# A change to a kernel

A Trainium2 kernel in raw Bass. Each change is traced through the code before it is run; then its result is given, and at the end why.

## The inputs

From the reference program:

~~~python
D_MODEL = 1024
BATCH = 1
SEQ = 256
DEPTH = 2
GRID_W = 64
CTX_LEN = 256
EPS = 1e-6
MIX_WIDTH = D_MODEL
FOURIER_WIDTH = MIX_WIDTH // 4
N_FOURIER_HEADS = 4
FOURIER_HEAD_DIM = FOURIER_WIDTH // N_FOURIER_HEADS
POOL_WIDTH = MIX_WIDTH // 4
POOL_WINDOWS = (2, 4, 8, 16)
POOL_GROUP_DIM = POOL_WIDTH // len(POOL_WINDOWS)
ATTN_WIDTH = MIX_WIDTH // 2
HEAD_DIM = 128
N_Q_HEADS = ATTN_WIDTH // HEAD_DIM
N_KV_HEADS = 2
Q_PER_KV = N_Q_HEADS // N_KV_HEADS
KV_WIDTH = N_KV_HEADS * HEAD_DIM
ROPE_HALF = HEAD_DIM // 2
ROPE_THETA = 10000.0
Q_BLOCK = 128
F_OFF = 0
P_OFF = F_OFF + FOURIER_WIDTH
Q_OFF = P_OFF + POOL_WIDTH
K_OFF = Q_OFF + ATTN_WIDTH
V_OFF = K_OFF + KV_WIDTH
IN_WIDTH = V_OFF + KV_WIDTH
N_EXPERTS = 16
EC_CAPACITY_FACTOR = 2
EXPERT_FF = D_MODEL
CHUNK = 64
D_RWKV = D_MODEL // 2
RWKV_HEAD = 64
RWKV_HEADS = D_RWKV // RWKV_HEAD
LORA_W = 64
LORA_A = 64
LORA_V = 32
LORA_G = 160
RWKV_GN_EPS = 64e-5
D_MLSTM = D_MODEL // 2
MLSTM_HEADS = 4
CONV_W = 4
def setup_inputs(seed=0):
    out = dict(first_inputs(seed))
    for name, value in second_inputs(seed + 1).items():
        if name != "x":
            out[name + "_2"] = value
    return out
def setup_inputs(seed=0):
    import zlib
    import numpy as np
    out = dict(_drawn_inputs(seed))
    spreads = {}
    factors = {'norm1_g': 6.621,
     'norm2_g': 4.078,
     'q_norm_g': 8.0,
     'k_norm_g': 8.0,
     'rw_w_up_2': 3.898,
     'rw_a0_2': 3.094,
     'rw_k_k_2': 197.382,
     'rw_gn_w_2': 58.832,
     'rw_gn_b_2': 129.879,
     'vres_bias_2': 200.0,
     'ml_conv_b_2': 8.0,
     'ml_i_bias_2': 200.0,
     'ml_norm_w_2': 52.93,
     'ffn1_norm_2': 8.0,
     'rw_k_a_2': 3.926,
     'rw_r_k_2': 4.021,
     'vres_down_2': 8.0,
     'vres_up_2': 8.0,
     'ffn2_norm_2': 8.0}
    for name, (base, spread) in spreads.items():
        noise = np.random.default_rng([zlib.crc32(name.encode()), seed]).standard_normal(out[name].shape)
        drawn = base * np.exp(spread * noise) if base else spread * noise
        out[name] = __import__('jax').numpy.asarray(drawn.astype(out[name].dtype))
    for name, factor in factors.items():
        out[name] = (out[name] * factor).astype(out[name].dtype)
    return out
~~~

## The kernel

This version passes the check below. Parts that the changes do not touch are left out, as marked.

~~~python
from contextlib import ExitStack
import numpy as np
import concourse.bass as bass
from concourse import mybir
F32 = mybir.dt.float32
ALU = mybir.AluOpType
ACT = mybir.ActivationFunctionType
AX = mybir.AxisListType
P = 128
D = 1024
KC = D // P
SEQ = 256
# ... lines 13 to 30 left out
CH = 64
# ... lines 32 to 36 left out
    def at(self, n):
        return self.base + n
# ... lines 39 to 50 left out
class Core:
    def __init__(self, nc, ctx):
# ... lines 53 to 117 left out
        self.beside = sig("branch_b_products")
        self.besideread = sig("branch_b_weighed")
# ... lines 120 to 130 left out
        self.tiles = []
# ... lines 132 to 135 left out
    def mark(self, ins, s):
        ins.then_inc(s.h, 1)
        s.count += 1
# ... lines 139 to 188 left out
class Norm:
    def __init__(self, K, X, H, sq, gain, source, eps=EPS):
        self.K, self.X, self.H, self.sq, self.gain, self.source, self.eps = K, X, H, sq, gain, source, eps
        self.sum, self.var, self.r = K.tmp[:, 0:SEQ], K.tmp[:, SEQ:2 * SEQ], K.tmp[:, 2 * SEQ:3 * SEQ]
    def refresh(self, v, c):
        K, x = self.K, self.X[:, c, :]
# ... lines 195 to 200 left out
        K = self.K
# ... lines 202 to 217 left out
        K = self.K
# ... lines 219 to 222 left out
        K, sq = self.K, self.sq
# ... lines 224 to 228 left out
    def tensor_mean(self, pe, bank):
        K = self.K
        pe.wait_ge(K.summed.h, K.summed.at(1))
        K.mark(pe.matmul(K.PS[:, bank, 0:SEQ], K.ones, self.sum, start=True, stop=True), K.mean)
    def vector_turn(self, v, st, bank):
        K = self.K
        v.wait_ge(K.mean.h, K.mean.at(1))
        st(v.tensor_scalar(self.var, K.PS[:, bank, 0:SEQ], 1.0 / D, self.eps, ALU.mult, ALU.add))
        K.mark(v.reciprocal(self.r, self.var), K.turned)
    def scalar_root(self, a_):
        K = self.K
# ... lines 240 to 248 left out
def unit_tensor(K, pe, n, bank):
    pe.wait_ge(K.dve.h, K.dve.at(1))
    K.mark(pe.matmul(K.PS[:, bank, 0:n], K.ones, K.tmp[:, 0:n], start=True, stop=True), K.pe)
def unit_vector(K, v, st, src, dst, n, bank):
# ... lines 253 to 258 left out
    st(v.tensor_scalar(K.tmp[:, 0:n], K.PS[:, bank, 0:n], 1.0 / D, EPS, ALU.mult, ALU.add))
# ... lines 260 to 262 left out
def ada_product(K, pe, sil, n, bank):
    w = K.slot(n).rearrange("p (k f) -> p k f", k=KC)
    for k in range(KC):
        q = 32 * (k % 4)
        m = pe.matmul(K.PS[q:q + 32, bank, :], sil[:, k, :], w[:, k, :], start=k < 4, stop=k >= 4,
                      skip_group_check=True, tile_position=(0, q))
    return m
def ada_pick(K, pe, rows, bank, at, first, last):
    for j in range(4):
        m = pe.matmul(K.PS[:, bank, at + 2 * j:at + 2 * j + 2], rows[:, j * P:(j + 1) * P], K.pick,
                      start=first and j == 0, stop=last and j == 3, skip_group_check=True)
    return m
def columns_of(K, bank, a, b):
    return K.PS[:, bank, a:b].rearrange("p (j s) -> p j s", s=2)
def opening_stage(K, sil, cT, R, H, rows, bias, ada, gain, ga, first):
    nc, n0, N = K.nc, K.eaten, 4
    one = 1 if first else 0
    with nc.Block() as block:
# ... lines 281 to 284 left out
        def _(a_):
# ... lines 286 to 290 left out
            unit_scalar_head(K, a_, R, H)
# ... lines 292 to 313 left out
        def _(v):
# ... lines 315 to 318 left out
            unit_vector(K, v, st, R, H, 512, 7)
# ... lines 320 to 325 left out
def heads_project_stage(K, H, n, ga, shift, sil, groups, loads, zero, x, sizes, gains, sq, turned, stat):
    nc, n0, tiles = K.nc, K.eaten, len(groups)
# ... lines 328 to 332 left out
    with nc.Block() as block:
# ... lines 334 to 337 left out
        for t, group in enumerate(groups):
# ... lines 339 to 356 left out
        def rotate(pe, h0, count):
            for j in range(count):
                pe.wait_ge(K.scaled.h, K.scaled.at(h0 + j + 1))
                m = pe.matmul(K.PS[:, ROTATED + j // 2, (j % 2) * SEQ:(j % 2 + 1) * SEQ], K.rotT, x[:, h0 + j, 0:SEQ],
                              start=j % 2 == 0, stop=j % 2 == 1, skip_group_check=True)
            K.mark(m, K.rotated)
        @block.tensor
        def _(pe):
            K.arrived(pe, n0)
            w = K.slot(n0).rearrange("p (k f) -> p k f", k=KC)
            for k in range(KC):
                pe.wait_ge(K.even.h, K.even.at(k + 1))
                pe.wait_ge(K.odd.h, K.odd.at(k + 1))
                for c, job in enumerate(groups[0]):
# ... lines 371 to 374 left out
            for t in range(1, tiles):
                K.arrived(pe, n0 + t)
                w = K.slot(n0 + t).rearrange("p (k f) -> p k f", k=KC)
                for job in groups[t]:
# ... lines 379 to 382 left out
                    elif job[0] == "p":
# ... lines 384 to 389 left out
                    if c == 8:
                        for i, (h, t_) in enumerate(cols):
                            if t_ == 0:
                                pe.wait_ge(K.squared.h, K.squared.at(h + 1))
                            m = pe.matmul(K.PS[:, SUMS, i:i + 1], sq[:, h, t_ * P:(t_ + 1) * P], K.ones[:, 0:1], start=i == 0,
                                          stop=i == nc_ - 1, skip_group_check=True)
# ... lines 396 to 401 left out
                    if c == 13:
                        pe.wait_ge(K.rooted.h, K.rooted.at(1))
                        for j in range(NKV):
                            for t_ in range(4):
                                i = nq + 4 * j + t_
                                m = pe.matmul(K.PS[:, SPREAD[j], t_ * P:(t_ + 1) * P], stat[:, i:i + 1].broadcast_to([P, P]), K.ident,
                                              start=t_ == 0, stop=t_ == 3, skip_group_check=True)
# ... lines 409 to 424 left out
        def _(v):
# ... lines 426 to 437 left out
            for c, job in enumerate(jobs):
# ... lines 439 to 441 left out
                elif job[0] == "t":
                    m = v.tensor_copy(job[4], K.PS[:, c % BANKS, 0:job[2]])
                elif job[0] == "a":
# ... lines 445 to 466 left out
def attention_stage(K, q, k, v_, jobs, prob, probT, stat, rms, mix, sil=None, rows=None, NA=0, sums=()):
# ... lines 468 to 472 left out
        at = h * (q.shape[2] // P) + qt
# ... lines 474 to 579 left out
def fourier_pool_stage(K, fp, pt, t0, W, scr, mix):
# ... lines 581 to 585 left out
    with nc.Block() as block:
        @block.tensor
        def _(pe):
            K.all_loaded(pe)
            for i in range(TT):
                for c in range(2):
                    m = pe.matmul(K.PS[:, i, c * 256:(c + 1) * 256], fp[:, c, t0 + i * P:t0 + (i + 1) * P],
                                  K.dft_d, start=c == 0, stop=c == 1, skip_group_check=True)
# ... lines 594 to 608 left out
            for c in range(2):
                m = pe.matmul(K.PS[:, 6, c * 256:(c + 1) * 256], W["pool"][:, c, :], Dp[:, c, :],
                              start=c == 0, stop=c == 1, skip_group_check=True)
            K.mark(m, K.pe)
            pe.wait_ge(K.dve.h, K.dve.at(3))
            for o in range(2):
                for c in range(2):
                    m = pe.matmul(K.PS[:, 7, o * 256:(o + 1) * 256], W["fourier"][:, c, o * P:(o + 1) * P], Y[:, c, :],
                                  start=o + c == 0, stop=o + c == 2, skip_group_check=True)
# ... lines 618 to 634 left out
def gather(pe, M, S, g, piece, bank):
    s, half = piece // 2, piece % 2
    for c in range(4):
        for t in range(TT):
            m = pe.matmul(bank[:, c * P:(c + 1) * P], M.Htm[:, s * TT + t, (4 * half + c) * P:(4 * half + c + 1) * P],
                          M.selr[g % 2][:, (t * S + s) * P:(t * S + s + 1) * P], start=c + t == 0, stop=c == 3 and t == TT - 1,
                          skip_group_check=True)
    return m
def expert_columns(M, g, piece, bank):
    s, half = piece // 2, piece % 2
    for c in range(4):
        yield (M.XS[g % 2][:, 4 * half + c, :, s * CAP:(s + 1) * CAP], bank[:, c * P:(c + 1) * P].rearrange("p (e c) -> p e c", c=CAP),
               4 * half + c, s)
# ... lines 648 to 659 left out
def mix_route_stage(K, mix, R, streams, ada, norm2, bias, sil, rows, wr, wr2, M):
# ... lines 661 to 675 left out
    with nc.Block() as block:
# ... lines 677 to 680 left out
        def _(pe):
            def side(c):
# ... lines 683 to 688 left out
                for t in range(nt):
                    pe.transpose(K.PS[:, 4 + c % 2, t * P:(t + 1) * P], R[:, c, t * P:(t + 1) * P], K.ident)
                for t in range(nt):
                    m = pe.matmul(LG[:, index(t) * NE:index(t) * NE + NE], R[:, c, t * P:(t + 1) * P], wr2[:, t // TT, c, :],
                                  start=c + t == 0, stop=c == KC - 1, skip_group_check=True)
                K.mark(m, K.turned)
            for c in range(KC):
# ... lines 696 to 704 left out
                if c == 0:
                    for k in range(KC):
                        m = pe.matmul(PR[0:2, 400:400 + NE], shift[:, k, :], wr[:, k, :], start=k == 0, stop=k == KC - 1,
                                      skip_group_check=True)
# ... lines 709 to 711 left out
                if c == 2:
                    pe.wait_ge(K.dve2.h, K.dve2.at(1))
                    for s in range(S):
                        pe.matmul(PR[:, 416 + s * NE:416 + s * NE + NE], K.ident[0:2, s:s + 1].broadcast_to([2, P]), low,
                                  start=s == 0, stop=True, skip_group_check=True)
# ... lines 717 to 721 left out
            for i in range(TT):
                m = pe.matmul(PR[0:S * NE, i * P:(i + 1) * P], aff[:, i * S * NE:(i + 1) * S * NE], K.ident, start=i == 0, stop=i == TT - 1,
                              skip_group_check=True)
# ... lines 725 to 766 left out
        def _(v):
# ... lines 768 to 774 left out
            for c in range(KC):
# ... lines 776 to 779 left out
                for s in range(S):
                    x = R[:, c, s * SEQ:(s + 1) * SEQ]
# ... lines 782 to 827 left out
def moe_stage(K, M, R, ga, shift, gate, streams, layer, loads):
    n0, S = K.eaten, streams
    hs, hT = M.hs, M.hT
# ... lines 831 to 848 left out
    with K.nc.Block() as block:
# ... lines 850 to 857 left out
        def _(pe):
# ... lines 859 to 870 left out
            def turn_hidden(e):
# ... lines 872 to 874 left out
                for c in range(KC):
                    m = pe.transpose(K.PS[:, TURNED, c * 64:c * 64 + S * CAP], hs[64:64 + S * CAP, c // 4, (c % 4) * P:(c % 4 + 1) * P],
# ... lines 877 to 895 left out
            for e in range(NE + 1):
# ... lines 897 to 914 left out
                for g, bank in turns(e):
                    if g >= 2:
                        pe.wait_ge(K.shared.h, K.shared.at(g - 1))
                    if bank == GIVEN:
# ... lines 919 to 921 left out
                    for j in range(S * TT):
                        s, t = j // TT, j % TT
                        m = pe.transpose(K.PS[:, bank, j * P:(j + 1) * P], M.Pg[g % 2][:, (t * S + s) * P:(t * S + s + 1) * P], K.ident)
                    K.mark(m, K.rooted)
                for g, p, bank in scatters(e):
# ... lines 927 to 930 left out
                    if p >= 2 and bank >= 6 and g < 3:
                        pe.wait_ge(K.added.h, K.added.at(added - 2))
                    elif p == 0:
                        pe.wait_ge(K.added.h, K.added.at(added))
                    s, c0 = p // 4, 2 * (p % 4)
                    for h in range(2):
                        m = pe.matmul(K.PS[:, bank, h * SEQ:(h + 1) * SEQ], M.Y[g % 2][:, s, (c0 + h) * P:(c0 + h + 1) * P],
                                      M.GT[g % 2][:, s * SEQ:(s + 1) * SEQ], start=h == 0, stop=h == 1, skip_group_check=True)
# ... lines 939 to 941 left out
        def _(a_):
# ... lines 943 to 946 left out
            def act_hidden(e):
                for hf in range(2):
                    a_.wait_ge(K.used.h, first(e) + 2 * hf + 2)
                    K.mark(a_.activation(hs[64:64 + S * CAP, hf, :], K.PS[0:S * CAP, hf, :], ACT.Silu), K.act)
# ... lines 951 to 968 left out
        def _(v):
            st = Steps(v, K.dve_order)
            def vector_hidden(e):
                for hf in range(2):
                    v.wait_ge(K.act.h, K.act.at(2 * e + hf + 1))
                    K.mark(v.tensor_tensor(hs[64:64 + S * CAP, hf, :], K.PS[64:64 + S * CAP, hf, :], hs[64:64 + S * CAP, hf, :], ALU.mult), K.dve)
# ... lines 975 to 980 left out
            for e in range(NE + 1):
# ... lines 982 to 985 left out
                for g, bank in turns(e):
                    v.wait_ge(K.rooted.h, K.rooted.at(g + 1))
                    K.mark(v.tensor_copy(M.GT[g % 2][:, 0:S * SEQ], K.PS[:, bank, 0:S * SEQ]), K.given)
                for g, p, bank in scatters(e):
# ... lines 990 to 994 left out
                    for h in range(2):
                        x = R[:, c0 + h, s * SEQ:(s + 1) * SEQ]
                        K.mark(v.scalar_tensor_tensor(out=x, in0=K.PS[:, bank, h * SEQ:(h + 1) * SEQ], scalar=gate[:, c0 + h, s:s + 1], in1=x,
# ... lines 998 to 1010 left out
    at, out = 0, {}
# ... lines 1012 to 1017 left out
CONST2, N_CONST2 = columns([("ident", P), ("ones", P), ("heads64", P), ("strict", CH), ("incl", CH), ("levelsT", 6 * CH),
                            ("eye2", CH), ("causal", TT * SEQ), ("keep", SEQ)])
VEC1, N_VEC1 = columns([("ada_b", 48), ("norm1", KC), ("norm2", KC), ("qg", 1), ("kg", 1), ("pool_scale", 2)])
def block1(K, T, second_block, layers=DEPTH):
    nc, A = K.nc, K.work
    R = K.R.rearrange("p (k t) -> p k t", k=KC)
# ... lines 1024 to 1027 left out
    K.ga2 = ga2
    for layer in range(layers):
# ... lines 1030 to 1056 left out
        opening_stage(K, sil, K.tmp[:, 0:16].rearrange("p (k s) -> p k s", k=KC), R, H, A[:, 0:2048], vc("ada_b"), ada, vc("norm1"), ga1,
                      layer == 0)
        row = [A[:, 9216 + 512 * i:9728 + 512 * i] for i in range(4)]
# ... lines 1060 to 1077 left out
        M = Arrays()
        M.Htm, M.hs, M.hT = A[:, 0:4096].rearrange("p (i f) -> p i f", i=4), A[:, 4096:5120].rearrange("p (h f) -> p h f", h=2), \
# ... lines 1080 to 1084 left out
        mix_route_stage(K, mix, R, streams, ada, vc("norm2"), vc("ada_b"), sil, A[:, 10752:11776].rearrange("p (i f) -> p i f", i=2), wr,
                        scr[:, 0:256].rearrange("p (s k e) -> p s k e", s=2, k=KC), M)
        moe_stage(K, M, R, ga2, ada[:, 24:32, :], ada[:, 40:48, :], streams, layer, second_block if last else [])
# ... lines 1088 to 1090 left out
NH = 8
NM = 4
NCH = SEQ // CH
# ... lines 1094 to 1096 left out
def ffn_stage(K, N, scr, headed, loads=()):
# ... lines 1098 to 1104 left out
    with nc.Block() as block:
        def first_hidden(pe, n):
            K.arrived(pe, n)
            w = K.slot(n).rearrange("p (k g f) -> p k g f", k=KC, g=2)
            for k in range(KC):
                if not headed:
                    pe.wait_ge(K.scaled.h, K.scaled.at(k + 1))
                for c in range(2):
                    for g in range(2):
                        m = pe.matmul(K.PS[:, 4 + c, g * SEQ:(g + 1) * SEQ], w[:, k, g, c * P:(c + 1) * P], H[:, k, :],
                                      start=g + k == 0, stop=g == 1 and k == KC - 1, skip_group_check=True)
# ... lines 1116 to 1119 left out
        def hidden(pe, j, n, wait):
            wait(n)
            w = K.slot(n).rearrange("p (k g f) -> p k g f", k=KC, g=2)
            for c in range(2):
                pe.wait_ge(K.dve.h, K.dve.at(0) + 2 * (j - 1) + c + 1)
                for g in range(2):
                    for k in range(KC):
                        m = pe.matmul(K.PS[:, 4 + c, g * SEQ:(g + 1) * SEQ], w[:, k, g, c * P:(c + 1) * P], H[:, k, :],
                                      start=g + k == 0, stop=g == 1 and k == KC - 1, skip_group_check=True)
                m.then_inc(K.pe.h, 1)
        def add(pe, j, b, n, wait, first=False, last=False):
            wait(n)
            w = K.slot(n).rearrange("p (c f) -> p c f", c=4)[:, 0:2, :]
            for c in range(2):
                pe.wait_ge(K.dve.h, K.dve.at(0) + 2 * j + c + 1)
                for o in range(KC):
                    m = pe.matmul(K.PS[:, o // 2, (o % 2) * SEQ:(o % 2 + 1) * SEQ], w[:, c, o * P:(o + 1) * P], hid[:, b, c, :],
                                  start=first and c == 0 and o % 2 == 0, stop=last and c == 1 and o % 2 == 1,
                                  skip_group_check=True)
# ... lines 1139 to 1236 left out
def mixer_stage(K, N, Z, QK, loads, A, vc, causal, VF, layer):
# ... lines 1238 to 1245 left out
    rows = slice(32, 32 + NM)
    one, f, n, lf, F_, g, _, em = (A.rows[rows, k * SEQ:(k + 1) * SEQ] for k in range(8))
    M = A.M[rows, :]
    mv, mo, YB = Z[:, 23:27, :], Z[:, 27:31, :], Z[:, 15:19, :]
    four = "p b (c t) -> p (b c) t"
    r, k_, v_, A_, LD, kk, C, E, BON = A.r, A.k, A.v, A.A, A.LD, A.kk, A.C, A.E, A.BON
    def bank(p):
# ... lines 1253 to 1258 left out
    with nc.Block() as block:
# ... lines 1260 to 1264 left out
        def _(pe):
            def scores(h):
# ... lines 1267 to 1271 left out
                for i in range(TT):
                    m = pe.matmul(K.PS[:, 5, i * SEQ:(i + 1) * SEQ], QK[:, NM + h, i * P:(i + 1) * P], QK[:, h, :],
                                  start=i == 0, stop=i == 1, skip_group_check=True)
                K.mark(m, K.scored)
            def head_out(h):
# ... lines 1277 to 1279 left out
                for t in range(TT):
                    for i in range(t + 1):
                        m = pe.matmul(K.PS[:, 6, t * 129:t * 129 + 129], A.D[:, h % 2, i, t * P:(t + 1) * P], A.VT[:, i, h, :],
                                      start=t + i == 0, stop=t == 1 and i == t, skip_group_check=True)
# ... lines 1284 to 1286 left out
            for k in range(KC):
                pe.wait_ge(K.scaled.h, K.scaled.at(k + 1))
                for c in range(4):
                    m = pe.matmul(K.PS[:, bank(c), 0:SEQ], wt[:, k, c * P:(c + 1) * P], H[:, k, :], start=k == 0, stop=k == KC - 1)
# ... lines 1291 to 1294 left out
            for p in range(4, last + 1):
# ... lines 1296 to 1300 left out
                for k in range(KC):
                    m = pe.matmul(K.PS[:, bank(p), 0:SEQ], wt[:, k, (p % 4) * P:(p % 4 + 1) * P], H[:, k, :],
# ... lines 1303 to 1312 left out
                if p == 9:
# ... lines 1314 to 1316 left out
                    for b, part in ((4, slice(0, 64)), (6, slice(64, 128))):
                        for c in range(4):
                            m = pe.matmul(K.PS[:, b + c // 2, (c % 2) * SEQ:(c % 2 + 1) * SEQ], A.wa[part, c * P:(c + 1) * P], Z[part, 12, :],
                                          start=c % 2 == 0, stop=c % 2 == 1, skip_group_check=True)
                        K.mark(m, K.lowrank)
                if p == 12:
                    pe.wait_ge(K.lowread.h, K.lowread.at(4))
                    for c in range(4):
                        o = K.PS[:, 4 + c // 2, (c % 2) * SEQ:(c % 2 + 1) * SEQ]
                        pe.matmul(o, A.gu[:, c * P:(c + 1) * P], Z[:, 13, :], start=c % 2 == 0, stop=False, skip_group_check=True)
                        m = pe.matmul(o, A.gu2[0:32, c * P:(c + 1) * P], Z[0:32, 14, :], start=False, stop=c % 2 == 1, skip_group_check=True)
# ... lines 1328 to 1347 left out
                if layer > 0 and p == 31:
                    pe.wait_ge(K.lowered.h, K.lowered.at(1))
                    pe.wait_ge(K.kept.h, K.kept.at(NM + 1))
                    for c in range(4):
                        m = pe.matmul(K.PS[:, 6 + c // 2, (c % 2) * SEQ:(c % 2 + 1) * SEQ], A.vu[0:32, c * P:(c + 1) * P], A.low[0:32, :],
                                      start=c % 2 == 0, stop=c % 2 == 1, skip_group_check=True)
# ... lines 1354 to 1371 left out
        def _(a_):
# ... lines 1373 to 1405 left out
            for b, (out, add) in enumerate(((LD, vc("w0")), (A_, vc("a0")))):
# ... lines 1407 to 1444 left out
        def _(v):
# ... lines 1446 to 1489 left out
            for p, chunk in enumerate(MIX_ORDER):
# ... lines 1491 to 1498 left out
                K.mark(v.tensor_tensor(Z[:, chunk, :], K.PS[:, bank(p), 0:SEQ], N.r, ALU.mult), K.read)
# ... lines 1500 to 1564 left out
                if p == 31:
                    v.wait_ge(K.hturned.h, K.hturned.at(1))
                    v.wait_ge(K.opened.h, K.opened.at(1))
                    for h in range(NM):
                        st.go(v.scalar_tensor_tensor(out=YB[:, h, :], in0=K.PS[:, 4 + h // 2, (h % 2) * SEQ:(h % 2 + 1) * SEQ],
# ... lines 1570 to 1607 left out
                if p == 40:
                    v.wait_ge(K.prepared.h, K.prepared.at(2))
                    st(v.tensor_tensor(r, r, E, ALU.mult))
                    K.mark(v.tensor_copy(A.wend, E[:, :, CH - 1:SEQ:CH]), K.prep)
# ... lines 1612 to 1621 left out
def out_stage(K, mix, N):
    nc, n0, R = K.nc, K.eaten, N.X
    with nc.Block() as block:
# ... lines 1625 to 1638 left out
        def _(v):
            for c in range(KC):
# ... lines 1641 to 1644 left out
                K.mark(v.tensor_tensor(R[:, c, :], K.PS[:, c, 0:SEQ], R[:, c, :], ALU.add), K.fresh)
# ... lines 1646 to 1655 left out
    per = KC // PIECES
# ... lines 1657 to 1684 left out
def unit(c, h):
    return (h % 2) * NH + (c // 2) * 4 + h // 2
def units(fn):
    last = None
    for c in range(NCH):
        for h in range(NH):
            o, f = (c % 2) * CH, (h % 2) * CH
            last = fn(c, c // 2, slice(o, o + CH), h, slice(f, f + CH), h // 2)
    return last
def paired_units(fn):
    last = None
    for i in range(TT):
        for h in range(NH):
            for c in (2 * i, 2 * i + 1):
                o, f = (c % 2) * CH, (h % 2) * CH
                last = fn(c, i, slice(o, o + CH), h, slice(f, f + CH), h // 2)
    return last
def rwkv_matrices_stage(K, Q, R, Kt, Bt, V, LT, MT, RK, RB, Vt, Ktt, Btt, Qtt):
    with K.nc.Block() as block:
        @block.tensor
        def _(pe):
            for n, (a, b) in enumerate(((Bt, Q), (Kt, Q), (Kt, R), (Bt, R))):
                m = units(lambda c, i, o, h, f, p: pe.matmul(
                    K.PS[o, 2 * n + h % 2, (unit(c, h) % NH) * CH:(unit(c, h) % NH + 1) * CH], a[f, p, c * CH:(c + 1) * CH],
                    b[f, p, c * CH:(c + 1) * CH], start=unit(c, h) % NH == 0, stop=c >= 2 and p == 3, skip_group_check=True))
                K.mark(m, K.pe)
            for n, a in enumerate((V, Kt, Bt, Q)):
# ... lines 1712 to 1717 left out
        def _(v):
            for n, (out, mask) in enumerate(((LT, K.strict), (MT, K.strict), (RK, K.incl), (RB, K.incl))):
                v.wait_ge(K.pe.h, K.pe.at(n + 1))
                K.mark(v.tensor_tensor(out, K.PS[:, 2 * n:2 * n + 2, :].rearrange("p i (h t) -> p (i h) t", h=NH),
                                       bc(mask, 1, TT * NH), ALU.mult), K.dve)
            v.wait_ge(K.dve.h, K.dve.at(4))
        @block.scalar
        def _(a_):
            for n, out in enumerate((Vt, Ktt, Btt, Qtt)):
# ... lines 1727 to 1730 left out
def rwkv_inverse_stage(K, LT, X, XT, Pr, off, levels, eye, MT, Vt, Qtt, MV, U, XQ):
    LEVELS = 6
    flat = "p (h t) -> p h t"
    def of(a, g):
        return a[:, g * NH:(g + 1) * NH, :]
    with K.nc.Block() as block:
        @block.vector
        def _(v):
            st = Steps(v, K.dve_order)
            def mask(b):
                st.go(v.tensor_tensor(off, LT, bc(levels[:, b, :], 1, TT * NH), ALU.mult))
            st.go(v.tensor_copy(X, bc(eye, 1, TT * NH)))
            mask(0)
            st.settle()
            K.mark(v.tensor_tensor(XT, X, off, ALU.subtract), K.dve)
            v.wait_ge(K.pe.h, K.pe.at(2))
            mask(1)
            for g in range(2):
                K.mark(v.tensor_tensor(of(X, g), of(X, g), K.PS[:, g, :].rearrange(flat, h=NH), ALU.subtract), K.dve)
            for b in range(1, LEVELS):
                v.wait_ge(K.pe.h, K.pe.at(4 * b))
                if b < LEVELS - 1:
                    st(v.tensor_tensor(off, LT, bc(levels[:, b + 1, :], 1, TT * NH), ALU.mult))
                for g in range(2):
                    v.wait_ge(K.pe.h, K.pe.at(4 * b + 1 + g))
                    m = v.tensor_tensor(of(XT, g), of(XT, g), K.PS[:, 4 + g, :].rearrange(flat, h=NH), ALU.subtract)
                    if b < LEVELS - 1:
                        st.go(m)
                        m = v.tensor_tensor(of(X, g), of(X, g), K.PS[:, 2 + g, :].rearrange(flat, h=NH), ALU.subtract)
                    K.mark(m, K.dve)
                v.wait_ge(K.dve.h, K.dve.at(2 * b + 3))
                st.settle()
            v.wait_ge(K.pe.h, K.pe.at(4 * LEVELS - 1))
            for b in range(2):
                st.go(v.tensor_copy(XQ.rearrange("p a (i b t) -> p b a i t", i=TT, b=2)[:, b, :, :, :],
                                    K.PS[:, 2 + b, :].rearrange("p (a i t) -> p a i t", a=4, i=TT)))
            v.wait_ge(K.pe.h, K.pe.at(4 * LEVELS))
            st(v.tensor_copy(U, K.PS[:, 0:2, :]))
        @block.scalar
        def _(a_):
            for b in range(1, LEVELS):
                for g in range(2):
                    a_.wait_ge(K.pe.h, K.pe.at(4 * b - 1 + g))
                    K.mark(a_.activation(of(Pr, g), K.PS[:, g, :].rearrange(flat, h=NH), ACT.Copy), K.act)
                if b == 1:
                    a_.wait_ge(K.pe2.h, K.pe2.at(1))
                    K.mark(a_.activation(MV, K.PS[:, 6:8, :], ACT.Copy), K.act2)
            a_.wait_ge(K.act.h, K.act.at(2 * LEVELS - 2))
        @block.tensor
        def _(pe):
            def product(bank, a, b, g):
                for i in range(TT):
                    for p in range(4):
                        for c in (2 * i, 2 * i + 1):
                            o, u = slice((c % 2) * CH, (c % 2) * CH + CH), unit(c, 2 * p + g)
                            m = pe.matmul(K.PS[o, bank + g, (u % NH) * CH:(u % NH + 1) * CH], a[o, u, :], b[o, u, :],
                                          start=u % NH == 0, stop=c >= 2 and p == 3, skip_group_check=True)
                return m
            pe.wait_ge(K.dve.h, K.dve.at(1))
            for g in range(2):
                K.mark(product(0, off, X, g), K.pe)
            K.mark(paired_units(lambda c, i, o, h, f, p: pe.matmul(
                K.PS[o, 6 + i, h * CH:(h + 1) * CH], MT[o, unit(c, h), :], Vt[o, i, h * CH:(h + 1) * CH],
                start=h == 0, stop=h == NH - 1, skip_group_check=True)), K.pe2)
            for b in range(1, LEVELS):
                for g in range(2):
                    pe.wait_ge(K.dve.h, K.dve.at(2 * b + g))
                    K.mark(product(0, off, X, g), K.pe)
                for g in range(2):
                    pe.wait_ge(K.act.h, K.act.at(2 * b - 1 + g))
                    if b < LEVELS - 1:
                        product(2, XT, Pr, g)
                    K.mark(product(4, Pr, XT, g), K.pe)
            pe.wait_ge(K.dve.h, K.dve.at(2 * LEVELS + 1))
            K.mark(paired_units(lambda c, i, o, h, f, p: pe.matmul(
                K.PS[f, 2 + c % 2, (2 * p + i) * CH:(2 * p + i + 1) * CH], Qtt[o, i, h * CH:(h + 1) * CH],
                XT[o, unit(c, h), :], start=i + p == 0, stop=c >= 2 and p == 3, skip_group_check=True)), K.pe)
            pe.wait_ge(K.act2.h, K.act2.at(1))
            K.mark(paired_units(lambda c, i, o, h, f, p: pe.matmul(
                K.PS[o, i, h * CH:(h + 1) * CH], XT[o, unit(c, h), :], MV[o, i, h * CH:(h + 1) * CH],
                start=h == 0, stop=h == NH - 1, skip_group_check=True)), K.pe)
    K.end()
# ... lines 1813 to 1819 stand in the diff
        return slice((h % 2) * CH, (h % 2) * CH + CH)
    def split(a):
        return a.rearrange("p (a b v) -> p b a v", b=2, v=CH)
    with nc.Block() as block:
        @block.sync
        def _(sp):
            K.refill(sp, n0, 3)
        @block.tensor
        def _(pe):
# ... lines 1829 to 1839 stand in the diff
                    K.arrived(pe, GATES)
                w = K.slot(GATES).rearrange("p (k f) -> p k f", k=KC)
# ... lines 1842 to 1874 stand in the diff
                for i in range(TT):
                    m = pe.transpose(K.PS[:, 3 + c // 2, (c % 2) * SEQ + i * P:(c % 2) * SEQ + (i + 1) * P], Y[:, i, c * P:(c + 1) * P], K.ident)
            K.mark(m, K.hturned)
            pe.wait_ge(K.besideread.h, K.besideread.at(KC))
            gate(2)
            gate(3)
            pe.wait_ge(K.kept.h, K.kept.at(1))
            K.arrived(pe, BRANCH)
            w = K.slot(BRANCH).rearrange("p (k f) -> p k f", k=4)
            for j in range(KC):
                if j < 2:
                    pe.wait_ge(K.lateread.h, K.lateread.at(j + 1))
                if j >= 4:
                    pe.wait_ge(K.weighed.h, K.weighed.at(j - 3))
                for k in range(4):
                    m = pe.matmul(K.PS[:, A_BANKS[j % 4], 0:SEQ], w[:, k, j * P:(j + 1) * P], YA[:, k, :], start=k == 0, stop=k == 3)
                K.mark(m, K.headed if j < KC - 1 else K.used)
        @block.scalar
        def _(a_):
            for b in range(2):
                K.mark(a_.activation(gb[:, 4 * b:4 * b + 4, :], gb[:, 4 * b:4 * b + 4, :], ACT.Sigmoid), K.opened)
            for c in early:
                K.mark(a_.activation(ga[:, c, :], ga[:, c, :], ACT.Sigmoid), K.opened)
            s = K.small[:, 128 + 16:128 + 32]
            a_.wait_ge(K.normed.h, K.normed.at(1))
            K.mark(a_.activation(s, s, ACT.Sqrt), K.vrooted)
            for j, c in enumerate(late):
                a_.wait_ge(K.lateread.h, K.lateread.at(j + 1))
                K.mark(a_.activation(ga[:, c, :], ga[:, c, :], ACT.Sigmoid), K.opened)
            a_.wait_ge(K.opened.h, K.opened.at(2 + KC))
        @block.vector
        def _(v):
            st = Steps(v, K.dve_order)
            def weigh_b(j):
                if j < KC - 1:
                    v.wait_ge(K.beside.h, K.beside.at(j + 1))
# ... lines 1911 to 1917 stand in the diff
                else:
                    v.wait_ge(K.used.h, GATES + 1)
                K.mark(v.tensor_tensor(ga[:, late[j], :], K.PS[:, LATE_BANKS[j], 0:SEQ], r, ALU.mult), K.lateread)
            for c in range(NCH):
                i, o = c // 2, half(c)
                if c == 0:
                    K.mark(v.tensor_scalar(SA[o, i, :], U[o, i, :], -1.0, None, ALU.mult), K.dve)
                else:
                    v.wait_ge(K.pe2.h, K.pe2.at(2 * c - 1))
                    for b in range(2):
                        m = v.scalar_tensor_tensor(out=split(SA[o, i, :])[:, b, :, :], in0=K.PS[o, b, 0:4 * CH].rearrange("p (a v) -> p a v", a=4),
                                                   scalar=-1.0, in1=split(U[o, i, :])[:, b, :, :], op0=ALU.mult, op1=ALU.subtract)
                        if b == 0:
                            st.go(m)
# ... lines 1932 to 1943 stand in the diff
                    for b in range(2):
                        m = v.tensor_tensor(split(Y[o, i, :])[:, b, :, :], K.PS[o, 3 + b, 0:4 * CH].rearrange("p (a v) -> p a v", a=4),
                                            split(Y[o, i, :])[:, b, :, :], ALU.add)
                        if b == 0:
                            st.go(m)
                K.mark(m, K.dve)
# ... lines 1950 to 1960 stand in the diff
            weigh_b(KC - 1)
            st(v.tensor_tensor(s, y, y, ALU.mult))
            st(v.tensor_reduce(var, s, AX.X, ALU.add))
            st(v.tensor_scalar(var, var, 1.0 / CH, GN_EPS, ALU.mult, ALU.add))
            K.mark(v.reciprocal(var, var), K.normed)
            read_gate(0)
            v.wait_ge(K.vrooted.h, K.vrooted.at(1))
            K.mark(v.tensor_tensor(y, y, bc(var, 2, CH), ALU.mult), K.normed)
            read_gate(1)
            v.wait_ge(K.hturned.h, K.hturned.at(1))
            for c in range(4):
                st.go(v.tensor_scalar(YA[:, c, :], K.PS[:, 3 + c // 2, (c % 2) * SEQ:(c % 2 + 1) * SEQ], gn_w[:, c:c + 1], gn_b[:, c:c + 1],
                                      ALU.mult, ALU.add))
            st.settle()
            st(v.tensor_tensor(YA, YA, BON, ALU.add))
            K.mark(v.tensor_tensor(YA, YA, G, ALU.mult), K.kept)
            read_gate(2)
            read_gate(3)
            v.wait_ge(K.opened.h, K.opened.at(2 + KC))
            v.wait_ge(K.besideread.h, K.besideread.at(KC))
            for j in range(KC):
                if j < KC - 1:
                    v.wait_ge(K.headed.h, K.headed.at(j + 1))
                else:
                    v.wait_ge(K.used.h, BRANCH + 1)
                K.mark(v.tensor_tensor(ga[:, j, :], K.PS[:, A_BANKS[j % 4], 0:SEQ], ga[:, j, :], ALU.mult), K.weighed)
                v.wait_ge(K.weighed.h, K.weighed.at(j + 1))
                st.go(v.tensor_tensor(out[:, j, :], ga[:, j, :], gb[:, j, :], ALU.add))
            st.settle()
    K.eaten += 3
    K.end()
def block2(K, T, layers=DEPTH):
    nc, m = K.nc, K.main
    chunks = "p (c t) -> p c t"
    X = m[:, 4096:6144].rearrange(chunks, c=KC)
    H = m[:, 0:2048].rearrange(chunks, c=KC)
    Z = m[:, 6144:6144 + ZC * SEQ].rearrange(chunks, c=ZC)
    F0 = 6144 + ZC * SEQ
    def array(at):
        return m[:, at:at + 4 * SEQ]
    def c4(a):
        return a.rearrange(chunks, c=4)
    s0, s1, s2, s3 = (array(1024 * i) for i in range(4))
    f0, f1, f2 = (array(F0 + 1024 * i) for i in range(3))
    z0, z1, z2, z3, z4, z5 = (array(6144 + SEQ * c) for c in (0, 4, 8, 19, 23, 27))
    VF = c4(array(F0 + 5 * 1024 + 512))
    assert F0 + 5 * 1024 + 512 + 1024 <= m.shape[1]
    vec = K.vec
    def vc(name):
        at, w = VEC2[name]
        return vec[:, at:at + w]
    K.strict, K.incl, K.heads64 = K.const("strict", CONST2), K.const("incl", CONST2), K.const("heads64", CONST2)
    K.ident, K.ones = K.const("ident", CONST2), K.const("ones", CONST2)
    causal = K.const("causal", CONST2).rearrange("p (i t) -> p i t", i=TT)
    H2 = m[:, 2048:4096].rearrange(chunks, c=KC)
    sq = Z[:, 40:48, :]
    def norm(name, source, h=H):
        return Norm(K, X, h, sq, vc(name), source)
    for layer in range(layers):
        K.ffn_src = (T["f1_in"][layer], T["f1_out"][layer])
        start = K.R.rearrange("p (k t) -> p k t", k=KC)[:, :, 0:SEQ]
        ffn_stage(K, norm("ffn1", "products" if layer > 0 else start), m[:, F0:F0 + 2560], False)
        mixed = norm("mix", "products")
        QK = m[:, 2048:4096].rearrange(chunks, c=8)
        aux = K.aux
        a = Arrays()
        a.wa, a.gu, a.gu2, a.G = aux[:, 0:512], aux[:, 512:1024], aux[:, 1024:1536], c4(aux[:, 1536:2560])
        a.vd, a.vu = aux[:, 2560:2816].rearrange("p (k f) -> p k f", k=KC), aux[:, 2816:3328]
        a.low, a.M = aux[:, 3328:3584], aux[:, 3584:3840]
        a.rows = m[:, F0 + 1032:F0 + 3080]
        a.VT = m[:, F0:F0 + 1032].rearrange("p (i h d) -> p i h d", i=TT, h=NM)
        a.hv = m[:, F0 + 1032:F0 + 2064].rearrange("p (i h d) -> p i h d", i=TT, h=NM)
        a.D = m[:, F0 + 2064:F0 + 3088].rearrange("p (b i t) -> p b i t", b=2, i=TT)
        a.LD, a.A = c4(array(F0 + 3088)), c4(array(F0 + 4112))
        a.r, a.k, a.v = c4(z0), c4(z1), c4(z2)
        a.kk, a.BON, a.C, a.E = c4(f0), c4(f1), c4(f2), c4(z3)
        a.vg, a.sq = c4(array(F0 + 2064)), z3
        a.gcol = K.small[:, 152:160].rearrange("p (i h) -> p i h", h=NM)
        a.ecol = K.small[:, 160:168].rearrange("p (i h) -> p i h", h=NM)
        a.mean = K.small[:, 128:136].rearrange("p (i h) -> p i h", h=NM)
# ... lines 2041 to 2049 left out
        def mat(a):
            return a.rearrange("p (u t) -> p u t", u=TT * NH)
# ... lines 2052 to 2064 left out
        K.ffn_src = (T["f2_in"][layer], T["f2_out"][layer])
        ffn_stage(K, second, m[:, F0:F0 + 2560], True, [(vec[:, 0:N_VEC2], T["vec2"][layer + 1])] if layer + 1 < layers else [])
    final_stage(K, norm("final", "products"), K.out)
def host_layout2(np, I, T, fm, col_tiles, ffn_tiles, row_tiles):
    c = np.ascontiguousarray
    L = DEPTH
# ... lines 2071 to 2081 left out
    gb = np.zeros((L, P, 1), np.float32)
    gb[:, 32:36, 0], gb[:, 64:68, 0] = I["ml_i_bias_2"], I["ml_f_bias_2"]
# ... lines 2084 to 2086 left out
    T["vec2"] = c(np.concatenate([fm(I["ffn1_norm_2"]), fm(I["mix_norm_2"]), mu, fm(I["rw_w0_2"]), fm(I["rw_a0_2"]), fm(I["rw_k_k_2"]),
                                  fm(I["rw_k_a_2"]), fm(I["rw_r_k_2"].reshape(L, 512)), fm(I["rw_gn_w_2"]), fm(I["rw_gn_b_2"]), fm(vb),
                                  conv, fm(I["ml_conv_b_2"]), fm(I["ml_norm_w_2"]), fm(I["ffn2_norm_2"]), gb, final], -1))
# ... lines 2090 to 2096 left out
def build_tiles(K, T, layers1=DEPTH, layers2=DEPTH):
# ... lines 2098 to 2123 left out
def program(nc, *args, layers1=DEPTH, layers2=DEPTH):
    T = dict(zip(INS, args[:-1]))
    out = args[-1]
    with ExitStack() as ctx:
        K = Core(nc, ctx)
# ... lines 2129 to 2132 left out
        K.R = main[:, 0:4096]
        K.H = main[:, 4096:8192]
        K.work = main[:, 8192:8192 + WORK]
        K.HW = main[:, 4096:4096 + 8192]
        K.main = main[:, :]
# ... lines 2138 to 2140 left out
        K.vec = sb("vectors", max(DEPTH * N_VEC1, N_VEC2))[:, :]
        K.small = sb("small", 384)[:, :]
        K.tmp = sb("tmp", 1024)[:, :]
        K.sil = sb("conditioning", 256)[:, :]
        K.aux = shared[:, N_CONST2:N_CONST2 + 3840]
        K.places = [ring[:, TILE * s:TILE * (s + 1)] for s in range(SLOTS)] + [shared[:, spare:spare + TILE], K.work[:, MIX:MIX + TILE], K.H]
        K.PS = ctx.enter_context(nc.psum_tensor("banks", [P, 8, 512], F32))[:, :, :]
# ... lines 2148 to 2150 left out
        K.ident, K.ones, K.rotT, K.pick, K.dft_d = (const(n) for n in ("ident", "ones", "rotT", "pick", "dft_d"))
        K.cos, K.sin, K.iota = const("cos"), const("sin"), const("iota")
        K.const = const
# ... lines 2154 to 2160 left out
        K.out = out
        with nc.Block() as block:
            @block.sync
            def _(sp):
                K.load(sp, [(K.tmp[:, 0:16], T["cT"]), (consts[:, 0:N_CONST1], T["consts1"]),
                            (K.vec[:, 0:DEPTH * N_VEC1].rearrange("p (l c) -> p l c", l=DEPTH), T["vec1"].rearrange("l p c -> p l c"))], K.first)
                R = K.R.rearrange("p (k t) -> p k t", k=KC)
                K.load(sp, [(R[:, :, 0:SEQ], T["xT"]), (R[:, :, SEQ:], T["ctxT"])], K.tokens)
# ... lines 2169 to 2173 left out
def host_constants(np):
# ... lines 2175 to 2177 left out
    for half in (0, 64):
        for i in range(32):
            rot[half + i, half + 32 + i] = -1.0
            rot[half + 32 + i, half + i] = 1.0
# ... lines 2182 to 2188 left out
    row = np.outer(inv, (t // 64).astype(np.float32)).astype(np.float32)
# ... lines 2190 to 2194 left out
    s = np.arange(P) % CH
    tt = np.arange(CH)
# ... lines 2197 to 2206 left out
    c["keep"] = np.tile(t % CH != 0, (P, 1))
# ... lines 2208 to 2211 left out
    for g, win in enumerate((2, 4, 8, 16)):
# ... lines 2213 to 2261 left out
~~~

## The check

Each version is built for the chip and then run in the instruction-level simulator with its race detector on. The run must end, and the outputs must be finite and agree with the reference within bounds. A version can fail by a data race, a semaphore race, a deadlock, NaN or inf, wrong values, a read of memory that it has not written, or a refusal by the build. The simulator fills memory that was never written with NaN and refuses most reads of bytes that still belong to an earlier tile.

## Change 1, to the kernel above

~~~diff
--- before.py
+++ after.py
@@ -1813,7 +1813,8 @@
 def recurrence_stage(K, XQ, R, RK, RB, Vt, Ktt, Btt, U, SA, S, Y, wend, sq, gn_w, gn_b, BON, G, YA, YB, H, r, gates, late, out):
     nc, n0 = K.nc, K.eaten
     GATES, BRANCH = n0 + 1, n0 + 2
-    LATE_BANKS, A_BANKS = (0, 1, 6, 7), (0, 1, 2, 5)
+    LATE_BANKS, A_BANKS, STATE = (0, 1, 6, 7), (0, 1, 2, 5), (2, 6)
+    B_BANKS, B_FREE = (7, 7, 6, 7, 6, 7, 6, 7), (0, 1, 0, 2, 3, 4, 5, 6)
     ga, gb = gates[:, 0:KC, :], gates[:, KC:2 * KC, :]
     early = [c for c in range(KC) if c not in late]
     def half(h):
@@ -1829,11 +1830,13 @@
             def beside(j):
                 if j == 0:
                     K.arrived(pe, n0)
-                if j >= 2:
-                    pe.wait_ge(K.besideread.h, K.besideread.at(j - 1))
+                if j == 2:
+                    pe.wait_ge(K.dve.h, K.dve.at(5))
+                elif j > 0:
+                    pe.wait_ge(K.besideread.h, K.besideread.at(B_FREE[j]))
                 w = K.slot(n0).rearrange("p (k f) -> p k f", k=4)
                 for k in range(4):
-                    m = pe.matmul(K.PS[:, 6 + j % 2, 0:SEQ], w[:, k, j * P:(j + 1) * P], YB[:, k, :], start=k == 0, stop=k == 3)
+                    m = pe.matmul(K.PS[:, B_BANKS[j], 0:SEQ], w[:, k, j * P:(j + 1) * P], YB[:, k, :], start=k == 0, stop=k == 3)
                 K.mark(m, K.beside if j < KC - 1 else K.used)
             def gate(j):
                 if j == 0:
@@ -1842,33 +1845,46 @@
                 for k in range(KC):
                     m = pe.matmul(K.PS[:, LATE_BANKS[j], 0:SEQ], w[:, k, j * P:(j + 1) * P], H[:, k, :], start=k == 0, stop=k == KC - 1)
                 K.mark(m, K.late if j < 3 else K.used)
+            def ahead(i):
+                for h in range(NH):
+                    f, hs = half(h), slice(h * CH, (h + 1) * CH)
+                    for c in (2 * i, 2 * i + 1):
+                        pe.matmul(K.PS[half(c), 5, hs], RK[half(c), unit(c, h), :], Vt[half(c), i, hs], start=h == 0, stop=False,
+                                  skip_group_check=True)
+                    for c in (2 * i, 2 * i + 1):
+                        if c < NCH - 1:
+                            pe.matmul(K.PS[f, STATE[c % 2], (h // 2) * CH:(h // 2 + 1) * CH], Ktt[half(c), i, hs], Vt[half(c), i, hs],
+                                      start=h < 2, stop=False, skip_group_check=True)
             for c in range(NCH):
                 i, o = c // 2, half(c)
                 if c > 0:
-                    pe.wait_ge(K.dve.h, K.dve.at(3 * c))
-                    for bank, a in ((0, XQ), (3, R)):
+                    for n, (bank, a) in enumerate(((0, XQ), (3, R))):
+                        pe.wait_ge(K.dve.h, K.dve.at(3 * c - 1 + n))
                         for h in range(NH):
                             f, p = half(h), h // 2
                             m = pe.matmul(K.PS[o, bank + h % 2, p * CH:(p + 1) * CH], a[f, p, c * CH:(c + 1) * CH], S[f, p, :],
                                           start=p == 0, stop=p == 3, skip_group_check=True)
                         K.mark(m, K.pe2)
+                if c % 2 == 0:
+                    ahead(i)
+                else:
+                    beside(2 * c - 1)
+                pe.wait_ge(K.dve.h, K.dve.at(3 * c + 1))
+                if c < NCH - 1:
+                    for h in range(NH):
+                        hs = slice(h * CH, (h + 1) * CH)
+                        m = pe.matmul(K.PS[half(h), STATE[c % 2], (h // 2) * CH:(h // 2 + 1) * CH], Btt[o, i, hs], SA[o, i, hs],
+                                      start=False, stop=h >= NH - 2, skip_group_check=True)
+                    K.mark(m, K.pe)
                 for h in range(NH):
-                    f, hs = half(h), slice(h * CH, (h + 1) * CH)
-                    pe.matmul(K.PS[o, 5, hs], RK[o, unit(c, h), :], Vt[o, i, hs], start=h == 0, stop=False, skip_group_check=True)
-                    if c < NCH - 1:
-                        pe.matmul(K.PS[f, 2, (h // 2) * CH:(h // 2 + 1) * CH], Ktt[o, i, hs], Vt[o, i, hs],
-                                  start=h < 2, stop=False, skip_group_check=True)
-                pe.wait_ge(K.dve.h, K.dve.at(3 * c + 1))
-                for h in range(NH):
-                    f, hs = half(h), slice(h * CH, (h + 1) * CH)
-                    if c < NCH - 1:
-                        pe.matmul(K.PS[f, 2, (h // 2) * CH:(h // 2 + 1) * CH], Btt[o, i, hs], SA[o, i, hs],
-                                  start=False, stop=h >= NH - 2, skip_group_check=True)
+                    hs = slice(h * CH, (h + 1) * CH)
                     m = pe.matmul(K.PS[o, 5, hs], RB[o, unit(c, h), :], SA[o, i, hs], start=False, stop=h == NH - 1, skip_group_check=True)
                 K.mark(m, K.pe)
+                if c == 2:
+                    beside(3)
                 beside(2 * c)
-                beside(2 * c + 1)
             gate(0)
+            beside(KC - 1)
             gate(1)
             pe.wait_ge(K.normed.h, K.normed.at(2))
             for c in range(4):
@@ -1911,7 +1927,7 @@
                 else:
                     v.wait_ge(K.used.h, n0 + 1)
                 v.wait_ge(K.opened.h, K.opened.at(1 + j // 4))
-                K.mark(v.tensor_tensor(gb[:, j, :], K.PS[:, 6 + j % 2, 0:SEQ], gb[:, j, :], ALU.mult), K.besideread)
+                K.mark(v.tensor_tensor(gb[:, j, :], K.PS[:, B_BANKS[j], 0:SEQ], gb[:, j, :], ALU.mult), K.besideread)
             def read_gate(j):
                 if j < 3:
                     v.wait_ge(K.late.h, K.late.at(j + 1))
@@ -1932,12 +1948,13 @@
                         else:
                             K.mark(m, K.dve)
                     st.settle()
-                v.wait_ge(K.pe.h, K.pe.at(c + 1))
                 if c < NCH - 1:
-                    new = K.PS[:, 2, 0:4 * CH].rearrange("p (a v) -> p a v", a=4)
+                    v.wait_ge(K.pe.h, K.pe.at(2 * c + 1))
+                    new = K.PS[:, STATE[c % 2], 0:4 * CH].rearrange("p (a v) -> p a v", a=4)
                     if c > 0:
                         st(v.tensor_tensor(S, S, new, ALU.add))
                     K.mark(v.tensor_tensor(S, S if c > 0 else new, bc(wend[:, :, c], 2, CH), ALU.mult), K.dve)
+                v.wait_ge(K.pe.h, K.pe.at(2 * c + 2 if c < NCH - 1 else 2 * c + 1))
                 m = v.tensor_copy(Y[o, i, :], K.PS[o, 5, :])
                 if c > 0:
                     st(m)
@@ -1950,11 +1967,13 @@
                 st.settle()
                 v.wait_ge(K.dve.h, K.dve.at(3 * c + 3 if c < NCH - 1 else 3 * c + 2))
                 if c < NCH - 1:
+                    if c > 0:
+                        weigh_b(2 * c - 1)
                     weigh_b(2 * c)
-                    weigh_b(2 * c + 1)
             y, s = Y.rearrange("p i (h d) -> p (i h) d", h=NH), sq.rearrange("p (g d) -> p g d", g=TT * NH)
             mean, var = K.small[:, 128:144], K.small[:, 144:160]
             st(v.tensor_reduce(mean, y, AX.X, ALU.add))
+            weigh_b(KC - 3)
             st(v.tensor_scalar(mean, mean, 1.0 / CH, None, ALU.mult))
             st(v.tensor_tensor(y, y, bc(mean, 2, CH), ALU.subtract))
             weigh_b(KC - 2)
~~~

### Trace

1. The hunks in order.
- Hunk 1 adds `STATE = (2, 6)`, `B_BANKS = (7,7,6,7,6,7,6,7)` and `B_FREE = (0,1,0,2,3,4,5,6)`.
- Hunk 2 changes `beside(j)`: bank `B_BANKS[j]`, with a wait on `dve` 5 for j=2 and on `besideread` `B_FREE[j]` for the other j>0.
- Hunk 3 adds `ahead(i)` (RK products into bank 5 and Ktt products into banks 2/6 for two chunks). It splits the S wait into `dve` 3c-1 and 3c, gives `K.pe` two marks per chunk, and moves the beside calls.
- Hunk 4: `weigh_b` reads `B_BANKS[j]`.
- Hunk 5: vector waits on `pe` 2c+1 before S and on 2c+2 (or 7) before Y, and reads `STATE[c % 2]`.
- Hunk 6: the weigh order becomes 0 | 1,2 | 3,4 | 5 after the first reduce | 6, 7.

2. Counts of `dve` (relative to base). c=0: SA 1, S 2, Y 3. c=1: 4, 5, 6. c=2: 7, 8, 9. c=3: SA 10, Y 11, with no S. The `st` steps count on `K.dve_order`, as `Steps(v, K.dve_order)` shows. PE waits at c=1 are 2, 3, then 4; at c=2 they are 5, 6, 7; at c=3 they are 8, 9, 10. Each first wait names the S mark, so the XQ products read a finished S; the second names the Y mark.

3. Counts of `pe`. c=0 marks 1 (state) and 2 (RB); c=1 marks 3, 4; c=2 marks 5, 6; c=3 marks only 7, because the state block sits under `if c < NCH - 1`. Vector waits 1,2; 3,4; 5,6; then `2 * c + 1` = 7. These agree. `pe2` keeps its two marks per c>0, so the SA wait of 2c-1 still names the XQ group.

4. Does vector overwrite S while the R products still read it? At c=1 the add into S follows `v.wait_ge(K.pe.h, K.pe.at(2 * c + 1))` = 3. That mark is on a Btt matmul issued after the R matmuls. The Trainium skill's tensor engine page says that MATMULs start and complete in program order, so the R reads are over. The same order covers the read of banks 3 and 4 in the Y add, which has no `pe2` wait of its own but follows `pe` 4.

5. Bank 5. `ahead(0)` writes both halves at c=0 with `start=h == 0` for each half. Does the second start wipe the first group? The halves are partitions 0-63 and 64-127, quadrants 0-1 and 2-3. By the Trainium skill's PSUM page a start clears the written quadrants only, so chunk 0's partials survive chunk 1's start. For h=1..7 the bits are clear and those columns are overwritten; RB then adds onto them.

6. Is bank 5 written while vector reads it? Vector copies half 0 after `pe` 2. The next PE write there is chunk 1's RB, after `dve` 3 and 4. At c=2 `ahead(1)` writes both halves after the wait on `dve` 6, chunk 1's Y mark, so both old copies are done. Chunk 3's RB comes after `dve` 10, beyond chunk 2's Y mark 9. No overlap arises.

7. Row tiles in one bank. In bank 5, row half 0 writes columns half 0 and row half 64 writes half 64: disjoint quadrants, and `product` in the inverse stage has this same layout. Measured collisions concern one bank × quadrant. For the state, chunk 0 uses rows 0-63 into bank 2 and chunk 1 rows 64-127 into bank 6; chunk 2 uses rows 0-63 into bank 2. The matching Btt uses `o`, the same row half. So no state bank receives both row tiles.

8. State groups. `start=h < 2` gives one start for output half 0 (h=0) and one for half 64 (h=1) in each state bank. Later heads use other columns, and Btt accumulates with `start=False`. Does anything touch bank 6 between `ahead(0)` and chunk 1's Btt? PE runs chunk 0's Btt in bank 2 and its RB in bank 5, beside(0) and beside(1), both bank 7, and XQ/R in banks 0, 1, 3, 4. Nothing clears bank 6. Bank 2 is rewritten by `ahead(1)` after `dve` 5, while its last read ended at `dve` 2.

9. Bank 6 handed to beside. beside(2) is issued at the end of c=1 and waits `dve` 5, the S mark following the add that reads bank 6. Vector reaches that with `pe` 3, already marked by PE, so there is no cycle. `ahead(1)` skips c=3 for state, so bank 6 belongs to beside from then on, until gate(2).

10. Beside reuse, by hand.
- j=1, bank 7, waits 1 read (j=0).
- j=3, bank 7, waits 2 (through j=1).
- j=4, bank 6, waits 3 (through j=2).
- j=5, bank 7, waits 4 (through j=3).
- j=6, bank 6, waits 5 (through j=4).
- j=7, bank 7, waits 6 (through j=5).

Vector weighs strictly 0 to 7, so each count names the right read. PE's issue order is 0 | 1, 2 | 3, 4 | 5, 6 | gate(0) | 7, also ascending, so `beside` j+1 is met by the right mark.

11. Deadlock question.
- c=0: vector passes `dve` 3, then weigh 0 needs `beside` 1; PE issues beside(0) after `pe` 2 without a read wait.
- c=1: beside(1) stands before the SA wait and needs `besideread` 1, which vector gives before its own c=1 work. Vector then needs `pe2` 1, already marked.
- Tail of c=1: weighs 1 and 2 need `beside` 2, 3, and beside(2) needs only `dve` 5.
- c=2: beside(3), beside(4) need reads 2 and 3, given in c=1's tail. Weighs 3 and 4 give 5 reads.
- c=3: beside(5) needs 4, beside(6) needs 5. Both are met.
- After: beside(7) needs 6 reads. Weigh 5 comes after the first reduce and needs `beside` 6, marked at beside(5). Weigh 6 needs 7, and weigh 7 needs `used` n0+1 from beside(7). gate(1) follows, before `read_gate(1)` needs it. The chain ends.

12. gate(0) now precedes the `used` mark of tile n0. Its `K.arrived(pe, GATES)` needs tile n0+1, which lies in another place of a multi-slot ring. The refill body is left out; a dependence of n0+1 on the release of n0 would require a ring of one tile, and `K.places` lists several. Bank 0 was last read by chunk 3's SA, `dve` 10, which PE has waited for. `used` is still marked in tile order n0, GATES, BRANCH.

13. Vector neighbours. `weigh_b(KC - 3)` between the reduce and the scale of `mean` touches `gb` and bank 7 only, and waits `opened` 2 since 5 // 4 = 1. The reduce is wrapped in `st`, as at the neighbouring weighs inside the chain; the body of `Steps` is left out. RK, Ktt and Vt come from an earlier stage, so reading them ahead is safe. All new names are defined, and the new slices start at partition 0 or 64.

14. Later banks. A_BANKS 2 and 5 are used after `kept`, long after their last vector reads. Gates 2 and 3 in banks 6 and 7 follow `besideread` 8.

15. Weighing. The riskiest new access is beside(2) into bank 6, just used by chunk 1's state; `pe.wait_ge(K.dve.h, K.dve.at(5))` closes it. Next is `ahead(1)` over bank 5, closed by the wait on `dve` 6. No fault was found; the remaining doubt is the unseen refill and how the simulator treats open groups in two halves of a bank. The forecast is a pass.

Verdict before the run: it passes the check (chance of passing: 90 in 100).

### Result

The version passed the check. It also gave the right result on a Trainium2 chip.

## Why change 1 passed

A near version failed with a data race:

~~~text
PsumBankConflict: PSUM bank conflict (core 0): PE WRITE(banks) and the earlier PE WRITE(banks) both use PSUM bank 2, partitions 0-31, and nothing orders them: the earlier instruction is PE instruction #4892 and engine PE is only synchronized with PE instructions through #4889. PSUM collision: two Tensor Engine matmuls from different row tiles (stationary operands at SBUF partitions 0 and 64, tiling mode 64x64) write the same PSUM bank quadrant (partitions 0-63 and 0-63) without ordering. The PE array runs different row tiles of one tiling mode concurrently; on trn2 this is NRT error 1004 (PSUM_COLLISION) at 4 or more fp32 columns per matmul and silently wrong sums at 1-2 columns.
[cut]
~~~

From that version to this one (the hunks that bear on the fault; 3 others are left out):

~~~diff
--- before.py
+++ after.py
@@ -1814,5 +1814,6 @@
     nc, n0 = K.nc, K.eaten
     GATES, BRANCH = n0 + 1, n0 + 2
-    LATE_BANKS, A_BANKS = (0, 1, 6, 7), (0, 1, 2, 5)
+    LATE_BANKS, A_BANKS, STATE = (0, 1, 6, 7), (0, 1, 2, 5), (2, 6)
+    B_BANKS, B_FREE = (7, 7, 6, 7, 6, 7, 6, 7), (0, 1, 0, 2, 3, 4, 5, 6)
     ga, gb = gates[:, 0:KC, :], gates[:, KC:2 * KC, :]
     early = [c for c in range(KC) if c not in late]
@@ -1830,9 +1831,11 @@
                 if j == 0:
                     K.arrived(pe, n0)
-                if j >= 2:
-                    pe.wait_ge(K.besideread.h, K.besideread.at(j - 1))
+                if j == 2:
+                    pe.wait_ge(K.dve.h, K.dve.at(5))
+                elif j > 0:
+                    pe.wait_ge(K.besideread.h, K.besideread.at(B_FREE[j]))
                 w = K.slot(n0).rearrange("p (k f) -> p k f", k=4)
                 for k in range(4):
-                    m = pe.matmul(K.PS[:, 6 + j % 2, 0:SEQ], w[:, k, j * P:(j + 1) * P], YB[:, k, :], start=k == 0, stop=k == 3)
+                    m = pe.matmul(K.PS[:, B_BANKS[j], 0:SEQ], w[:, k, j * P:(j + 1) * P], YB[:, k, :], start=k == 0, stop=k == 3)
                 K.mark(m, K.beside if j < KC - 1 else K.used)
             def gate(j):
@@ -1851,7 +1854,6 @@
                     for c in (2 * i, 2 * i + 1):
                         if c < NCH - 1:
-                            at = 4 * CH * (c % 2) + (h // 2) * CH
-                            pe.matmul(K.PS[f, 2, at:at + CH], Ktt[half(c), i, hs], Vt[half(c), i, hs],
-                                      start=h < 2 and c % 2 == 0, stop=False, skip_group_check=True)
+                            pe.matmul(K.PS[f, STATE[c % 2], (h // 2) * CH:(h // 2 + 1) * CH], Ktt[half(c), i, hs], Vt[half(c), i, hs],
+                                      start=h < 2, stop=False, skip_group_check=True)
             for c in range(NCH):
                 i, o = c // 2, half(c)
@@ -1867,10 +1869,10 @@
                     ahead(i)
                 else:
-                    beside(2 * c)
+                    beside(2 * c - 1)
                 pe.wait_ge(K.dve.h, K.dve.at(3 * c + 1))
                 if c < NCH - 1:
                     for h in range(NH):
-                        hs, at = slice(h * CH, (h + 1) * CH), 4 * CH * (c % 2) + (h // 2) * CH
-                        m = pe.matmul(K.PS[half(h), 2, at:at + CH], Btt[o, i, hs], SA[o, i, hs],
+                        hs = slice(h * CH, (h + 1) * CH)
+                        m = pe.matmul(K.PS[half(h), STATE[c % 2], (h // 2) * CH:(h // 2 + 1) * CH], Btt[o, i, hs], SA[o, i, hs],
                                       start=False, stop=h >= NH - 2, skip_group_check=True)
                     K.mark(m, K.pe)
@@ -1948,5 +1951,5 @@
                 if c < NCH - 1:
                     v.wait_ge(K.pe.h, K.pe.at(2 * c + 1))
-                    new = K.PS[:, 2, 4 * CH * (c % 2):4 * CH * (c % 2 + 1)].rearrange("p (a v) -> p a v", a=4)
+                    new = K.PS[:, STATE[c % 2], 0:4 * CH].rearrange("p (a v) -> p a v", a=4)
                     if c > 0:
                         st(v.tensor_tensor(S, S, new, ALU.add))
~~~

The easiest place to break is `ahead(i)`, which issues the Ktt products of two chunks with no wait between them. Chunk 0 has its stationary operand at `half(0)`, partitions 0-63. Chunk 1 has it at partitions 64-127. Both write the output half `f`. The deciding rule is on the Trainium skill's PSUM page and in the message: different row tiles of one tiling mode must not write one PSUM bank and quadrant without ordering.

`K.PS[f, STATE[c % 2], ...]` keeps it. For the state products, row tile 0 writes only bank 2 (chunks 0 and 2) and row tile 64 only bank 6 (chunk 1). The same bank appears in the Btt product and in `new`.

The near version wrote `K.PS[f, 2, at:at + CH]` for both chunks, at disjoint columns. Its message names bank 2, "SBUF partitions 0 and 64" and partitions 0-63, likely the two Ktt matmuls of one even head. Disjoint columns do not help, because the rule goes by bank and quadrant.

Before the change bank 2 also served both row tiles, but one chunk at a time, with the next chunk's products behind `pe.wait_ge(K.dve.h, K.dve.at(3 * c))`.

Giving bank 6 to the state obliges beside to yield it: `B_BANKS` keeps j=0 and 1 in bank 7, and beside(2) waits on `dve` 5, which follows the add that reads bank 6.

The trace in hindsight. The forecast was right. Step 7 decided it: row half 0 goes to bank 2, row half 64 to bank 6, and in bank 5 each row half writes its own output half. Steps 5, 8, 9, 10 and 11 hold on recount: `dve` 5 releases bank 6, and the read counts 1, 2, 3, 4, 5, 6 name the right reads.

Step 15 ranked the reuse of bank 6 by beside(2) as riskiest, while the near run failed at the place step 7 closes.

Step 12 rests on the left-out refill body and guesses from `K.places`. Step 13 rests on the left-out `Steps`. The pass settles both for this run, and the simulator and chip passes settle the doubt about open groups in two halves of a bank.

To carry over. When matmuls of several chunks are issued ahead without waits, list each one's stationary start partition beside its output bank and quadrants. Different row tiles of one tiling mode need different banks or quadrants, or an ordering wait or explicit drain; disjoint columns of one bank are not enough.
